# A change to a kernel

A Trainium2 kernel in raw Bass. Each change is traced through the code before it is run; then its result is given, and at the end why.

## The inputs

From the reference program:

~~~python
D_MODEL = 1024
BATCH = 1
SEQ = 256
DEPTH = 1
DEC_BATCH = 1
DEC_SEQ = 2048
PAST_LEN = 128
GRID_W = 64
EPS = 1e-6
N_HEADS = 8
N_KV_HEADS = 2
HEAD_DIM = 64
D_ATTN = N_HEADS * HEAD_DIM
D_KV = N_KV_HEADS * HEAD_DIM
Q_BLOCK = 128
ROPE_THETA = 10000.0
SSM_HEADS = 8
SSM_HEAD_DIM = 64
D_SSM = SSM_HEADS * SSM_HEAD_DIM
SSM_STATE = 64
SSM_GROUPS = 2
CONV_K = 5
CHUNK = 128
D_XBC = D_SSM + 2 * SSM_GROUPS * SSM_STATE
D_MIX = D_ATTN + D_SSM
D_IN_PROJ = D_ATTN + 2 * D_KV + D_SSM + D_XBC + 2 * SSM_HEADS
N_EGROUPS = 4
EXPERTS_PER_GROUP = 8
N_EXPERTS = N_EGROUPS * EXPERTS_PER_GROUP
TOP_K = 2
D_EXPERT = 512
MOE_BLOCK = 128
N_MOD = 6
kernel_name = "hymba_axial_gqa_bissd_hmoe_encoder"
~~~

The reference program's inputs, by name, type and shape:

~~~text
x_prompt: float32 [1, 256, 1024]
x_sample: float32 [1, 2048, 1024]
c_prompt: float32 [1, 1024]
c_sample: float32 [1, 1024]
w_ada: float32 [1, 1024, 6144]
b_ada: float32 [1, 6144]
norm1_g: float32 [1, 1024]
w_in: float32 [1, 1024, 2064]
q_norm_g: float32 [1, 64]
k_norm_g: float32 [1, 64]
attn_out_g: float32 [1, 512]
conv_w: float32 [1, 5, 1, 768]
conv_b: float32 [1, 768]
a_log: float32 [1, 2, 8]
dt_bias: float32 [1, 2, 8]
d_skip: float32 [1, 8]
ssm_norm_g: float32 [1, 512]
w_out: float32 [1, 1024, 1024]
norm2_g: float32 [1, 1024]
w_rg: float32 [1, 1024, 4]
b_rg: float32 [1, 4]
w_re: float32 [1, 4, 1024, 8]
b_re: float32 [1, 4, 8]
w1: float32 [1, 32, 1024, 512]
w3: float32 [1, 32, 1024, 512]
w2: float32 [1, 32, 512, 1024]
final_g: float32 [1024]
~~~

## The kernel

This version passes the check below. Parts that the changes do not touch are left out, as marked.

~~~python
import itertools
import math
from contextlib import ExitStack
import numpy as np
import concourse.bass as bass
from concourse import mybir
F32 = mybir.dt.float32
I32 = mybir.dt.int32
F32R = mybir.dt.float32r
ALU = mybir.AluOpType
ACT = mybir.ActivationFunctionType
AX = mybir.AxisListType
P = 128
D = 1024
KC = D // P
S_PROMPT, S_SAMPLE = 256, 2048
T = S_PROMPT + S_SAMPLE
NT = T // P
NT0 = S_PROMPT // P
ST = 256
NST = T // ST
HD = 64
NH, NKV = 8, 2
# ... lines 24 to 37 left out
NG, EG = 4, 8
NE = NG * EG
# ... lines 40 to 42 left out
MOD_FIRST, MOD_LAST, MOD_PART = 2 * D, 5 * D, 512
MOD_SIDE = 3
# ... lines 45 to 48 left out
def wait_alone(eng, sem, value, passed):
    if isinstance(value, int):
        wait(eng, sem, value)
    else:
        eng.wait_ge(sem, value)
        eng.sem_inc(passed, 1)
class Tally:
    def __init__(self, eng, sem):
        self.eng, self.sem, self.base, self.n = eng, sem, 0, 0
# ... lines 58 to 60 left out
    def link(self, instruction):
        self.done(instruction)
        self.eng.wait_ge(self.sem, self.base + self.n)
    def here(self):
        return self.base + self.n
    def at(self, base):
        self.base, self.n = base, 0
def rows_of(vector, n, length, offset=0):
    return bass.AP(tensor=vector.tensor, offset=offset, ap=[[0, n], [1, length]])
def mod_cols(start, j):
    return slice(start + j * MOD_PART, start + (j + 1) * MOD_PART)
def side_rows(j):
    return slice(j % MOD_SIDE * 32, j % MOD_SIDE * 32 + 2)
def setup_phase(nc, I, S, R):
    ctx = ExitStack()
    with ctx:
        def sb(name, shape, dt=F32):
            return ctx.enter_context(nc.sbuf_tensor(name, shape, dt))
        def sem(name):
            return ctx.enter_context(nc.semaphore(name))
        NV = 16 + 8 + 8 + TAPS * XC + XC + 4 + 4
        HALF, SIDES = MOD_PART // 2, 2
# ... lines 83 to 85 left out
        NJ = MOD_FIRST // MOD_PART
        wada = sb("w_ada_tiles", [P, 3, KC, MOD_PART])
        mod = sb("b_ada_and_mod", [P, NJ, HALF])
# ... lines 89 to 96 left out
        mod_ready, mod_done, mod_turned = sem("mod_ready"), sem("mod_done"), sem("mod_turned")
# ... lines 98 to 104 left out
        def _(sp):
            at = 0
            for src in ("c_prompt", "c_sample", "norm1_g", "norm2_g", "conv_w", "conv_b", "attn_out_g", "ssm_norm_g"):
# ... lines 108 to 112 left out
                sp.dma_start(rows[at:at + n, :], flat.rearrange("(r p) -> r p", p=P)).then_inc(rows_in, 16)
# ... lines 114 to 117 left out
            def load_ada(j):
                if j >= 3:
                    sp.wait_ge(mod_ready, j - 2)
                sp.dma_start(wada[:, j % 3], wv[:, :, mod_cols(0, j)]).then_inc(w_in_sem[j % 3], 16)
            load_ada(0)
            for h in range(SIDES):
                src = bass.AP(tensor=I["b_ada"].tensor, offset=h * HALF, ap=[[0, 2], [MOD_PART, NJ], [1, HALF]])
                sp.dma_start(mod[side(h), :, :], src).then_inc(bada_in, 16)
# ... lines 126 to 133 left out
            sp.dma_start(S["w_ada_ahead"][:, :, :], wv[:, 0:KC // 2, mod_cols(MOD_FIRST, 0)]).then_inc(S["ada_ahead_in"], 16)
# ... lines 135 to 140 left out
        def _(pe):
            def turn_x(j):
                pe.wait_ge(S["xhat_ready"], j + 1)
                for k in range(KC):
                    last = nc.tensor.transpose(ps_x[:, j, k, :], xhat[:, j, k * P:(k + 1) * P], S["ident"][:, :])
                last.then_inc(S["x_turned"], 1)
            def modulate(j):
                pe.wait_ge(w_in_sem[j % 3], 16 * (j // 3 + 1))
                wait(pe, mod_done, SIDES * (j - 1))
# ... lines 150 to 153 left out
                last.then_inc(mod_ready, 1)
            def turn_mod(j):
                pe.wait_ge(mod_done, SIDES * (j + 1))
# ... lines 157 to 184 left out
        def _(dve):
# ... lines 186 to 193 left out
            for j in range(NJ):
                dve.wait_ge(mod_ready, j + 1)
                for h in range(SIDES):
                    nc.vector.tensor_tensor(mod[side(h), j, :], ps_m[side(h), j % 2, 0:HALF], mod[side(h), j, :], ALU.add).then_inc(mod_done, 1)
            dve.wait_ge(mod_turned, NJ)
# ... lines 199 to 218 left out
def input_phase(nc, I, S, R):
    ctx = ExitStack()
    with ctx:
        def sb(name, shape, dt=F32):
            return ctx.enter_context(nc.sbuf_tensor(name, shape, dt))
        def sem(name):
            return ctx.enter_context(nc.semaphore(name))
# ... lines 226 to 243 left out
        consts_in, pool_zero = sem("consts_in"), sem("pool_zero")
# ... lines 245 to 258 left out
        def _(sp):
            def load_x(s):
                for j in range(2):
                    wait_alone(sp, xhat_ready, s * 2 - 1 + j, S["passed"])
                    sp.dma_start(x[:, j, :], I["x_sample"][0, bass.ds((s - 1) * ST + j * P, P), :]).then_inc(x_in[j], 16)
            sp.dma_start(rope[:, :, :, :], I["const_rope"]).then_inc(consts_in, 16)
            for h0, n, name in ((0, NH, "q_norm_g"), (NH, NKV, "k_norm_g")):
                src = bass.AP(tensor=I[name].tensor, offset=0, ap=[[0, P], [0, n], [1, HD]])
                sp.dma_start(gain[:, h0:h0 + n, :], src).then_inc(consts_in, 16)
            for s, p, g in steps(sp):
# ... lines 269 to 271 left out
                for j in range(2):
                    rows = bass.ds(s * ST + j * P, P)
                    wait_alone(sp, z_staged, s * 2 + j + 1, S["passed"])
                    sp.dma_start(R["z"][rows, :], zs[:, j, :]).then_inc(z_out[j], 16)
                    wait_alone(sp, q_staged, s * 2 + j + 1, S["passed"])
                    sp.dma_start(R["qT"][:, :, rows], qTs[:, :, :]).then_inc(q_out, 16)
                wait_alone(sp, conv_ready, s + 2, S["passed"])
                col = (s - 1) * ST + (CONV_BASE[1] - 2) if g else CONV_BASE[0] - 2
                sp.dma_start(conv_rows[:, :, bass.ds(col, ST)], conv[:, :, :]).then_inc(conv_stored, 16)
# ... lines 281 to 285 left out
            sp.wait_ge(conv_stored, 16 * NST)
            sp.wait_ge(q_out, 16 * NT)
            for j in range(2):
                sp.wait_ge(z_out[j], 16 * NST)
# ... lines 290 to 341 left out
        def _(pe):
            w = S["w_in"]
            def turn_x(s, j):
                pe.wait_ge(xhat_ready, s * 2 + j + 1)
                wait(pe, n1_ready, s * 2 + j)
                for k in range(KC):
                    last = nc.tensor.transpose(ps_x[:, k, :], xhat[:, j, k * P:(k + 1) * P], S["ident"][:, :])
                last.then_inc(x_turned, 1)
            def project(p, j, r, parts):
                at = 0
                for c0, n in parts:
                    for k in range(KC):
                        last = nc.tensor.matmul(ps_o[:, r, at:at + n], n1T[:, p, k, j * P:(j + 1) * P], w[:, k, c0:c0 + n],
                                                start=(k == 0), stop=(k == KC - 1))
                    at += n
# ... lines 357 to 364 left out
            def turn_qk(s, j):
                wait_alone(pe, qr_ready, s * 2 + j + 1, S["passed"])
                wait_alone(pe, q_staged, s * 2 + j, S["passed"])
# ... lines 368 to 370 left out
                wait_alone(pe, k_kept, s * 2 + j, S["passed"])
# ... lines 372 to 374 left out
            def weights(s, n):
                if isinstance(s, int) and s == 0:
                    pe.wait_ge(S["w_in_loaded"][n], 16 * len(W_IN_PARTS[n]))
            for s, p, g in steps(pe):
# ... lines 379 to 388 left out
                    wait(pe, z_staged, s * 2 + 1) if j else wait(pe, raw_ready, s * 3)
                    weights(s, 2)
                    project(p, j, 2, W_IN_PARTS[2])
                weights(s, 3)
# ... lines 393 to 402 stand in the diff
        @block.vector
        def _(dve):
            own = Tally(dve, dve_own)
            split = Tally(dve, kq_own)
# ... lines 407 to 413 left out
            def heads(s, g, j):
# ... lines 415 to 429 left out
                for part, half, fn in zip(parts, (0, 1, 1, 0), (0, 1, 0, 1)):
                    table = rope[:, bass.ds(t, 1), fn, :].rearrange("p o (a d) -> p o a d", a=2).to_broadcast([P, NQK, 2, HD // 4])
                    last = nc.vector.tensor_tensor(part, halves[:, :, :, half, :], table, ALU.mult)
                own.link(last)
                nc.vector.tensor_tensor(out[:, :, :, 0, :], parts[0], parts[1], ALU.subtract)
                nc.vector.tensor_tensor(out[:, :, :, 1, :], parts[2], parts[3], ALU.add).then_inc(qr_ready, 1)
            def keep_qk(s, j):
# ... lines 437 to 439 left out
                nc.vector.tensor_tensor(qTs[HD:P, :, :].bitcast(F32R), ps_q[0:HD, :, :], qTs[0:HD, :, :], ALU.subtract).then_inc(q_staged, 1)
                dve.wait_ge(k_turned, s * 2 + j + 1)
                cols = bass.ds(s * ST + j * P, P)
                nc.vector.tensor_scalar(S["kT1"][0:HD, :, cols], ps_k[0:HD, 0:NKV, :], 1.0, None, ALU.mult)
                split.link(nc.vector.tensor_scalar(S["kT2"][0:HD, :, cols], ps_k[0:HD, 0:NKV, :], 1.0, None, ALU.mult))
                nc.vector.tensor_tensor(S["kT2"][HD:P, :, cols], ps_k[0:HD, 0:NKV, :], S["kT2"][0:HD, :, cols].bitcast(F32),
                                        ALU.subtract).then_inc(k_kept, 1)
# ... lines 447 to 459 left out
            dve.wait_ge(consts_in, 48)
# ... lines 461 to 495 left out
def attention_phase(nc, I, S, R, g):
# ... lines 497 to 504 left out
    HALF = KT // 2
    NS = NKV * HALF
    SLOTS = 8 if g else 4
    NJ = 0 if g else (MOD_LAST - MOD_FIRST) // MOD_PART
# ... lines 509 to 513 left out
    with ctx:
        def sb(name, shape, dt=F32):
            return ctx.enter_context(nc.sbuf_tensor(f"{name}_{g}", shape, dt))
        def sem(name):
            return ctx.enter_context(nc.semaphore(f"{name}_{g}"))
        qm = sb("q_for_max", [P, 2, NH, P], F32R)
        qh = sb("q_rounded_twice", [P, 2, NH, P], F32R)
        ql = sb("q_rest_and_max", [HD + NH, 2, NH, P], F32R)
        mx = sb("part_max", [P, 2, NH, H])
        nm = sb("neg_max", [P, 2, NH])
        pf = sb("probs", [P, SLOTS, 2 * W])
        acc = sb("prob_sums", [P, 2 * W]) if HALF > 1 else None
# ... lines 526 to 534 stand in the diff
        fold = sb("fold_halves", [P, HD])
        ones = sb("two_ones", [P, 2])
        ob = sb("attn_rows", [P, 2, NH, HD])
        ps_m = ctx.enter_context(nc.psum_tensor(f"ps_max_{g}", [P, 2, 512], F32))
        ps_s = ctx.enter_context(nc.psum_tensor(f"ps_scores_{g}", [P, 2, 1024], F32))
# ... lines 540 to 547 left out
        def is_last(t):
            return isinstance(t, int) and t == NQ - 1
        def load_scan(sp):
            for name in ("dt_bias", "a_log", "d_skip"):
                sp.dma_start(S[name][:, :], rows_of(I[name], P, S[name].shape[1])).then_inc(S["ssm_smalls"], 16)
            sp.dma_start(S["masks"][:, :, :], I["const_masks"]).then_inc(S["ssm_smalls"], 16)
            rows = R["conv"].rearrange("(c p) t -> p c t", p=P)
# ... lines 555 to 559 left out
        def late(t, p, step, delay):
            back = -((step - delay) // NS) if step < delay else 0
            n = step - delay + back * NS
            if n >= NS or (isinstance(t, int) and t - back < 0):
# ... lines 564 to 570 left out
        def _(sp):
            def load(dst, t, hi, done):
                rows = slice(0, HD) if hi else slice(HD, P)
                sp.dma_start(dst.bitcast(F32), R["qT"][rows, :, bass.ds((t + first) * P, P)]).then_inc(done, 16)
# ... lines 575 to 577 left out
            def load_q(t, p):
                for r in (slice(0, HD), slice(HD, P)):
                    load(qh[r, p, :, :], t, True, q_in[p])
                load(ql[0:HD, p, :, :], t, False, q_in[p])
# ... lines 582 to 596 stand in the diff
                    wait_alone(sp, m_scores, (t + 1) * NM, S["passed"])
                    load_for_max(t + 2, p)
                if not (isinstance(t, int) and t == 0):
                    wait_alone(sp, o_taken, t * NKV, S["passed"])
                    sp.dma_start(R["mix"][bass.ds((t + first - 1) * P, P), 0:NH * HD],
                                 ob[:, 1 - p, :, :].rearrange("p h d -> p (h d)")).then_inc(stored[1 - p], 16)
            sp.wait_ge(o_taken, NQ * NKV)
# ... lines 604 to 614 stand in the diff
            def maximum(t, p, n):
                h, part = divmod(n, H)
                if n == 0:
                    pe.wait_ge(qm_in[p], (t - p) * 16 + 32)
# ... lines 619 to 655 left out
            def follow(t, p, step):
                if at := late(t, p, step, D_PV):
                    weigh(*at)
                if (at := late(t, p, step, D_TURN)) and last_of_group(at[2]):
                    turn(at[0], at[2] // HALF)
# ... lines 661 to 676 left out
            for n in range(NJ // MOD_SIDE):
                pe.wait_ge(ada_in[n], 16 * MOD_SIDE)
# ... lines 679 to 681 left out
                for k in range(KC):
                    for j in range(n * MOD_SIDE, (n + 1) * MOD_SIDE):
                        at = j * KC + k - KC // 2
                        w = wada[:, at, :] if at >= 0 else S["w_ada_ahead"][:, k, :]
                        last = nc.tensor.matmul(ps_s[side_rows(j), n, 0:MOD_PART], S["csilu"][:, k, :], w, start=(k == 0), stop=(k == KC - 1))
                last.then_inc(mod_ready, 1)
        @block.scalar
        def _(act):
# ... lines 690 to 696 left out
            def follow(t, p, step):
                if (at := late(t, p, step, D_OT)) and last_of_group(at[2]):
                    kv = at[2] // HALF
                    act.wait_ge(pv_done, at[0] * NS + at[2] + 1)
                    wait(act, o_turned, (at[0] - 1) * NKV + kv + 1)
# ... lines 702 to 709 left out
        def _(dve):
# ... lines 711 to 722 left out
            def add(t, p, n):
                kv, group, at = n // HALF, t * NKV + n // HALF, n % HALF
                whole = acc[:, :] if HALF > 1 else pf[:, slot(p, n), :]
                if HALF == 1 or at > 0:
                    dve.wait_ge(exp_done, t * NS + n + 1)
                if at == 1:
                    wait(dve, acc_ready, group)
                    nc.vector.tensor_tensor(acc[:, :], pf[:, slot(p, n - 1), :], pf[:, slot(p, n), :], ALU.add).then_inc(acc_done, 2)
                elif at > 1:
                    dve.wait_ge(acc_done, t * NS + n)
                    nc.vector.tensor_tensor(acc[:, :], acc[:, :], pf[:, slot(p, n), :], ALU.add).then_inc(acc_done, 1)
                if at == HALF - 1:
# ... lines 735 to 746 left out
            def follow(t, p, step):
                if at := late(t, p, step, D_ADD):
                    add(*at)
                if (at := late(t, p, step, D_OUT)) and last_of_group(at[2]):
                    take(at[0], at[1], at[2] // HALF)
# ... lines 752 to 755 left out
            for t, p in query_tiles(dve, NQ):
                for n in range(NS):
                    if not is_last(t):
# ... lines 759 to 761 left out
                    if n == ROW_STEP and not is_last(t):
                        spread_max(t + 1, 1 - p)
            for step in AFTER_LAST:
                follow(NQ - 1, 1, step)
            for j in range(NJ):
# ... lines 767 to 773 stand in the diff
def ssm_phase(nc, I, S, R):
    ctx = ExitStack()
    H, N2, W = SSM_H, 2 * SSM_H, D_SSM
    GW = W // SSM_G
    HG = SSM_H // SSM_G
    ACS, EA, DT, DTDE, CD, NACS = range(6)
    with ctx:
        def sb(name, shape, dt=F32):
            return ctx.enter_context(nc.sbuf_tensor(name, shape, dt))
        def sem(name):
            return ctx.enter_context(nc.semaphore(name))
# ... lines 785 to 815 left out
        def _(gp):
# ... lines 817 to 819 left out
            def split_c(c, p):
                wait_alone(gp, turned, c - 1, S["passed"])
# ... lines 822 to 825 left out
            def diag_sums(c, d):
                wait_alone(gp, bc_ready, c * 2 + d - 1, S["passed"])
# ... lines 828 to 831 left out
            def scale_x(c, p):
                wait_alone(gp, xt_ready, c + 1, S["passed"])
                wait_alone(gp, sm_ready, c + 1, S["passed"])
                wait_alone(gp, y_ready, c - 1, S["passed"])
# ... lines 836 to 855 left out
        def _(act):
# ... lines 857 to 874 left out
            def copy_chunk(c, p):
                wait_alone(act, turned, c - 1, S["passed"])
                wait_alone(act, yof_ready, c - 1, S["passed"])
# ... lines 878 to 894 left out
            def keep_back(c):
                wait_alone(act, st_ready, c + 1, S["passed"])
# ... lines 897 to 974 left out
        def _(dve):
# ... lines 976 to 1012 left out
            def stage(c, p):
                wait(dve, xd_ready, c - 1)
                wait(dve, e_ready, c * 2 - 2)
                nc.vector.tensor_scalar(sm[:, p], stats[:, bass.ds(c, 1), :, :].rearrange("p o k h -> p (o k) h"), 1.0, None, ALU.mult).then_inc(sm_ready, 1)
# ... lines 1017 to 1056 left out
def back_phase(nc, I, S, R):
# ... lines 1058 to 1062 left out
    with ctx:
        def sb(name, shape, dt=F32):
            return ctx.enter_context(nc.sbuf_tensor(name, shape, dt))
        def sem(name):
            return ctx.enter_context(nc.semaphore(name))
# ... lines 1068 to 1084 left out
        def _(sp):
# ... lines 1086 to 1090 left out
            for k in range(NT):
                sp.wait_ge(gated, k + 1)
                sp.dma_start(R["mix"][chunk(k) * P:(chunk(k) + 1) * P, W:2 * W], ym[:, k % SLOTS, :]).then_inc(stored[k % SLOTS], 16)
# ... lines 1094 to 1157 left out
def output_phase(nc, I, S, R):
    ctx = ExitStack()
    with ctx:
        def sb(name, shape, dt=F32):
            return ctx.enter_context(nc.sbuf_tensor(name, shape, dt))
        def sem(name):
            return ctx.enter_context(nc.semaphore(name))
        NR = NG + NE
        w = S["w_out"]
        wr = sb("router_w", [P, KC, NR])
        br = sb("router_b", [P, NR])
        gate = sb("gate1_rows", [P, 2, D])
        a2 = sb("scale2_rows", [P, 2, D])
        s2 = sb("shift2_rows", [P, 2, D])
        g2 = sb("norm2_row", [P, D])
# ... lines 1173 to 1178 left out
        wh = sb("w_out_rounded", [P, KC, D], F32R)
        wl = sb("w_out_rest", [P, KC, D], F32R)
# ... lines 1181 to 1183 left out
        junk = S["x_and_B"][:, KC * D + D:KC * D + 2 * D]
        st = sb("mix_stat", [P, 2, 3, 3])
        hs = sb("h_stat", [P, 2, 3])
        ps_m = ctx.enter_context(nc.psum_tensor("ps_mixT", [P, KC, P], F32))
# ... lines 1188 to 1194 stand in the diff
        h_ready, hs_ready, n2_ready, n_turned, nT_ready, r_ready, r_taken = (
            sem(n) for n in ("h_ready", "hs_ready", "n2_ready", "n_turned", "nT_ready", "r_ready", "r_taken"))
        act_own, dve_own = sem("act_own_o"), sem("dve_own_o")
        block = ctx.enter_context(nc.Block())
        SPANS = ((0, 512), (512, 768), (768, 1024))
        def is_last(t):
            return isinstance(t, int) and t == NT - 1
        def before_last(t):
            return isinstance(t, int) and t >= NT - 2
        def group(t):
            return 0 if isinstance(t, int) and t < NT0 else 1
# ... lines 1206 to 1212 stand in the diff
                src = I["x_sample"][0, bass.ds((t - NT0) * P, P), :] if group(t) else I["x_prompt"][0, t * P:(t + 1) * P, :]
                sp.dma_start(x[:, p, :], src).then_inc(x_in[p], 16)
            load_mix(0, 0)
            for name, at in (("attn_out_g", 0), ("ssm_norm_g", 512)):
                sp.dma_start(gains[:, at:at + 512], rows_of(I[name], P, 512)).then_inc(gains_in, 16)
            load_mix(1, 1)
            load_x(0, 0)
            sp.dma_start(g2[:, :], rows_of(I["norm2_g"], P, D)).then_inc(consts_in, 16)
# ... lines 1221 to 1237 stand in the diff
                wait_alone(sp, n2_ready, t + 1, S["passed"])
                sp.dma_start(R["n2"][rows, :], n2[:, p, :]).then_inc(n2_out[p], 16)
            for p in range(2):
                sp.wait_ge(h_out[p], 16 * NT // 2)
                sp.wait_ge(n2_out[p], 16 * NT // 2)
        @block.scalar
        def _(act):
            own = Tally(act, act_own)
            def mix_rms(t, p):
                act.wait_ge(m_in[p], (t - p) * 8 + 16)
# ... lines 1248 to 1256 left out
                act.wait_ge(n_turned, t + 1)
                act.activation(n2T[:, p], ps_n[:, :, :], ACT.Copy).then_inc(nT_ready, 1)
            def round_mT(t, p):
                act.wait_ge(m_turned, t + 1)
# ... lines 1261 to 1266 stand in the diff
            act.wait_ge(S["w_out_loaded"], 16)
            for k in range(KC):
                act.activation(wh[:, k, :], w[:, k, :], ACT.Copy).then_inc(wh_ready, 1)
            for t, p in query_tiles(act, NT):
                own.at(2 + t * 2 - (1 if is_last(t) else 0))
                if not is_last(t):
                    round_mT(t + 1, 1 - p)
                if not before_last(t):
                    mix_rms(t + 2, p)
                if not (isinstance(t, int) and t == 0):
                    take_n2T(t - 1, 1 - p)
                h_rms(t, p)
            take_n2T(NT - 1, 1)
        @block.tensor
        def _(pe):
            def turn_mix(t, p):
# ... lines 1283 to 1287 left out
                last.then_inc(m_turned, 1)
# ... lines 1289 to 1301 left out
            def project(t, p):
                pe.wait_ge(mTh_ready, t + 1)
                pe.wait_ge(mTl_ready, t)
                if isinstance(t, int) and t == 1:
                    pe.wait_ge(wh_ready, KC)
                    pe.wait_ge(wl_ready, KC)
                wait(pe, o_taken, t)
                for n in range(2):
                    for k in range(KC):
                        cols = slice(n * 512, (n + 1) * 512)
                        nc.tensor.matmul(ps_o[:, cols], mTh[:, p, k, :], wh[:, k, cols], start=(k == 0), stop=False)
                        nc.tensor.matmul(ps_o[:, cols], mTh[:, p, k, :], wl[:, k, cols], start=False, stop=False)
                        last = nc.tensor.matmul(ps_o[:, cols], mTl[:, p, k, :], wh[:, k, cols], start=False, stop=(k == KC - 1))
# ... lines 1315 to 1325 stand in the diff
                first = isinstance(t, int) and t == 0
                if not is_last(t):
                    turn_mix(t + 1, 1 - p)
                if first:
                    project_first()
                else:
                    project(t, p)
                if not first:
                    turn_n2(t - 1, 1 - p)
                if not (isinstance(t, int) and t < 2):
                    route(t - 2, p)
            turn_n2(NT - 1, 1)
# ... lines 1338 to 1340 left out
        def _(dve):
# ... lines 1342 to 1348 left out
            def rest_mT(t, p):
                dve.wait_ge(mTh_ready, t + 1)
                nc.vector.tensor_tensor(mTl[:, p], ps_m[:, :, :], mTh[:, p].bitcast(F32), ALU.subtract).then_inc(mTl_ready, 1)
# ... lines 1352 to 1358 left out
            def norm2(t, p, g):
# ... lines 1360 to 1363 left out
                own.link(nc.vector.scalar_tensor_tensor(n2[:, p, :], h[:, p, :], hs[:, p, 2:3], a2[:, g, :], ALU.mult, ALU.mult))
                nc.vector.tensor_tensor(n2[:, p, :], n2[:, p, :], s2[:, g, :], ALU.add).then_inc(n2_ready, 1)
            def take_logits(t):
                dve.wait_ge(r_ready, t + 1)
                nc.vector.tensor_tensor(S["logits"][:, bass.ds(t, 1), :], ps_r[:, 0:NR].rearrange("p (o n) -> p o n", o=1),
                                        br[:, :].rearrange("p (o n) -> p o n", o=1), ALU.add).then_inc(r_taken, 1)
# ... lines 1370 to 1390 stand in the diff
            take_logits(NT - 2)
            take_logits(NT - 1)
def load_weights(sp, I, S, e, j, names, done):
    for name in names:
        src = I[name][0, bass.ds(e, 1), :, :].rearrange("o (k p) n -> p (o k) n", p=P)
# ... lines 1396 to 1398 left out
def route_phase(nc, I, S, R):
    ctx = ExitStack()
    NR = NG + NE
    MB = TABLE_BLOCKS
    NJ = (6 * D - MOD_LAST) // MOD_PART
    with ctx:
        def sb(name, shape, dt=F32):
            return ctx.enter_context(nc.sbuf_tensor(name, shape, dt))
        def sem(name):
            return ctx.enter_context(nc.semaphore(name))
# ... lines 1409 to 1411 left out
        gk = sb("group_key", [P, 6, NT, NG])
        g1 = sb("group_scalars", [P, 12, NT])
        ek = sb("expert_key", [P, 8, NT, EG])
        big = sb("route_big", [P, 5, NT, NE])
        pre = sb("tile_prefix", [P, NT + 1, NE])
        ex = sb("expert_counts", [P, 6, NE])
        exi = sb("expert_counts_int", [P, 2, NE], I32)
# ... lines 1419 to 1423 left out
        fl = sb("expert_used", [P, 5, NE])
# ... lines 1425 to 1431 left out
        wada = sb("w_ada_last", [P, NJ, KC, MOD_PART])
        mod_row = sb("mod_last", [P, MOD_PART])
        bada = sb("b_ada_last", [P, MOD_PART])
# ... lines 1435 to 1440 left out
        ada_in, mod_ready, mod_done = (sem(n) for n in ("ada_last_in", "mod_last_ready", "mod_last_done"))
# ... lines 1442 to 1455 left out
        def _(sp):
            sp.dma_start(rank_w[:, :], I["const_rank"]).then_inc(loaded, 16)
            sp.dma_start(ones[:, :], I["const_masks"][:, 2, :]).then_inc(loaded, 16)
            sp.dma_start(tables[:, :], rows_of(I["const_tables"], P, 12 + MB + P)).then_inc(loaded, 16)
            for j in range(NJ):
                cols = mod_cols(MOD_LAST, j)
                sp.dma_start(bada[side_rows(j), :], rows_of(I["b_ada"], 2, MOD_PART, cols.start)).then_inc(ada_in, 16)
# ... lines 1463 to 1480 left out
        def _(act):
# ... lines 1482 to 1485 left out
            for j in range(NJ):
                act.wait_ge(mod_done, j + 1)
                act.dma_start(R["mod"][:, mod_cols(MOD_LAST, j)], mod_row[side_rows(j), :]).then_inc(S["mod_out"], 16)
            act.wait_ge(S["mod_out"], 16 * NJ)
        @block.tensor
        def _(pe):
# ... lines 1492 to 1503 left out
            pe.wait_ge(ada_in, 32 * NJ)
# ... lines 1505 to 1507 left out
            last.then_inc(mod_ready, 1)
# ... lines 1509 to 1514 left out
        def _(dve):
# ... lines 1516 to 1529 left out
            V.tensor_tensor(gk[:, 2], lg, over(g1[:, 0, :], NG), ALU.subtract).then_inc(both, 1)
# ... lines 1531 to 1538 left out
            V.tensor_tensor(g1[:, 5, :], g1[:, 2, :], g1[:, 1, :], ALU.subtract).then_inc(both, 1)
# ... lines 1540 to 1586 left out
            V.tensor_copy(S["first_block"][0:1, 0:NE], ps_w[0:1, P:P + NE]).then_inc(tables_ready, 1)
# ... lines 1588 to 1605 left out
            dve.wait_ge(mod_ready, 1)
            dve.wait_ge(ada_in, 32 * NJ)
            for j in range(NJ):
                V.tensor_tensor(mod_row[side_rows(j), :], ps_g[side_rows(j), :], bada[side_rows(j), :], ALU.add).then_inc(mod_done, 1)
# ... lines 1610 to 1626 left out
def expert_phase(nc, I, S, R):
    ctx = ExitStack()
    MB = MAX_BLOCKS
    PIECES, RING, PW = 12, 4, 2048
    UP_END, DOWN_END = (3, 7), (9, 11)
    with ctx:
        def sb(name, shape, dt=F32):
            return ctx.enter_context(nc.sbuf_tensor(name, shape, dt))
        def sem(name):
            return ctx.enter_context(nc.semaphore(name))
# ... lines 1637 to 1644 left out
        wh = sb("weights_rounded", [P, RING, PW], F32R)
        wl = sb("weights_rest", [P, RING, PW], F32R)
# ... lines 1647 to 1673 left out
        def _(sp):
# ... lines 1675 to 1677 left out
            with sp.Fori(1, NE // 2) as i:
                for j in range(2):
                    before = sp.value_load(S["first_block"][0:1, bass.ds(i * 2 + j - 1, 1)], min_val=0, max_val=MB + 1)
                    e = sp.value_load(S["turn_expert"][0:1, bass.ds(i * 2 + j, 1)], min_val=0, max_val=NE - 1)
                    wait_alone(sp, up_split, before + 1, S["passed"])
                    wait_alone(sp, up_in[j], i * 32, S["passed"])
                    load_weights(sp, I, S, e, j, ("w1", "w3"), up_in[j])
                    wait_alone(sp, down_split, before + 1, S["passed"])
                    wait_alone(sp, down_in[j], i * 16, S["passed"])
                    load_weights(sp, I, S, e, j, ("w2",), down_in[j])
            for j in range(2):
                sp.wait_ge(up_in[j], 16 * NE)
                sp.wait_ge(down_in[j], 16 * NE // 2)
        @block.gpsimd
        def _(gp):
            n = pairs(gp)
            def gather(b, j, turn):
                wait_alone(gp, xg_in[j], turn * 16, S["passed"])
                nc.gpsimd.tensor_copy(idx[:, j, :].rearrange("p (a o) -> p a o", a=1), table[:, bass.ds(b, 1), :]).then_inc(idx_ready, 1)
                wait_alone(gp, idx_ready, b + 1, S["passed"])
                wait_alone(gp, turned, b * 2 - 2, S["passed"])
                gp.indirect_dma_start(xg[:, j, :], None, R["n2"], bass.IndirectOffsetOnAxis(ap=idx[:, j, 0:1], axis=0)).then_inc(xg_in[j], 16)
            def scatter(b, j, turn):
                nc.gpsimd.tensor_copy(didx[:, j, :].rearrange("p (a o) -> p a o", a=1), table[:, bass.ds(b, 1), :]).then_inc(didx_ready, 1)
                wait_alone(gp, didx_ready, b + 1, S["passed"])
                wait_alone(gp, y_taken, b * 2 + 4, S["passed"])
# ... lines 1704 to 1717 left out
            for j in range(2):
                wait_alone(gp, xg_in[j], n * 16 + (32 - 16 * j), S["passed"])
        @block.tensor
        def _(pe):
# ... lines 1722 to 1767 left out
            with pe.Fori(0, n) as i:
                b0, b1 = i * 2, i * 2 + 1
# ... lines 1770 to 1782 left out
                turn_h(b1, 1)
                down(b0, 0, i, 9)
                down(b1, 1, i, 10)
                down(b1, 1, i, 11)
                turn(b1 + 2, 1, 0, i + 1)
        @block.scalar
        def _(act):
            n = pairs(act)
            def of_block(b):
                return [table_value(act, b, k, lo, hi) for k, lo, hi in ((0, 0, 1), (1, 1, NE // 2), (2, 1, NE // 2))]
            def round_weights(i, s, buf):
                if isinstance(i, int) and s == 0:
                    act.wait_ge(up_in[0], 32)
                elif s % PIECES in (0, 4):
                    for j in range(2):
                        wait_alone(act, up_in[j], buf[1 + j] * 32, S["passed"])
                if s % PIECES in (8, 10):
                    for j in range(2):
                        wait_alone(act, down_in[j], buf[1 + j] * 16, S["passed"])
                wait_alone(act, used, i * PIECES + s + 1, S["passed"])
                act.activation(split_piece(wh, s), raw_piece(s, buf[0]), ACT.Copy).then_inc(hi_done, 1)
            def round_x(b, j, r):
                act.wait_ge(turned, b * 2 + r + 1)
                act.activation(xh[:, j, r * 4:r * 4 + 4, :], ps_x[:, :, :], ACT.Copy).then_inc(xh_done, 1)
# ... lines 1807 to 1822 left out
            round_x(0, 0, 0)
            round_x(0, 0, 1)
            with act.Fori(0, n) as i:
                b0, b1 = i * 2, i * 2 + 1
                round_x(b1, 1, 0)
                buf0 = of_block(b0)
# ... lines 1829 to 1836 stand in the diff
                round_weights(i, 8, buf0)
                round_x(b0 + 2, 0, 0)
                round_weights(i, 9, buf0)
                round_h(b0, 0)
                round_weights(i, 10, buf1)
                round_x(b0 + 2, 0, 1)
                silu(b1, 1, i, UP_END[1])
# ... lines 1844 to 1846 left out
                round_h(b1, 1)
# ... lines 1848 to 1850 left out
                take_y(b1, 1, i, 10)
                round_weights(i, 14, after)
                take_y(b1, 1, i, 11)
        @block.vector
        def _(dve):
# ... lines 1856 to 1858 left out
            def rest_weights(i, s, buf):
                dve.wait_ge(hi_done, i * PIECES + s + 1)
                nc.vector.tensor_tensor(split_piece(wl, s), raw_piece(s, buf), split_piece(wh, s).bitcast(F32), ALU.subtract).then_inc(lo_done, 1)
            def release(i, s, split):
                wait_alone(dve, lo_done, i * PIECES + s + 1, split)
            def rest_x(b, j, r):
                dve.wait_ge(xh_done, b * 2 + r + 1)
                part = slice(r * 4, r * 4 + 4)
                nc.vector.tensor_tensor(xl[:, j, part, :], ps_x[:, :, :], xh[:, j, part, :].bitcast(F32), ALU.subtract).then_inc(xl_done, 1)
# ... lines 1868 to 1870 left out
            def rest_h(b, j):
                dve.wait_ge(hh_done, b + 1)
                nc.vector.tensor_tensor(hl[:, j], ps_h[:, :, :], hh[:, j].bitcast(F32), ALU.subtract).then_inc(hl_done, 1)
# ... lines 1874 to 1880 left out
            rest_x(0, 0, 0)
            rest_x(0, 0, 1)
            with dve.Fori(0, n) as i:
                b0, b1 = i * 2, i * 2 + 1
                buf0, buf1, after = buffer_of(b0), buffer_of(b1), buffer_of(b0 + 2)
                rest_x(b1, 1, 0)
# ... lines 1887 to 1894 stand in the diff
                gate(b0, 0)
                rest_weights(i, 8, buf0)
                rest_x(b0 + 2, 0, 0)
                rest_weights(i, 9, buf0)
# ... lines 1899 to 1901 left out
                rest_x(b0 + 2, 0, 1)
                gate(b1, 1)
                rest_weights(i, 11, buf1)
                release(i, DOWN_END[1], down_split)
                rest_h(b1, 1)
# ... lines 1907 to 1911 left out
def combine_phase(nc, I, S, R, O):
    ctx = ExitStack()
    RING = 6
    with ctx:
        def sb(name, shape, dt=F32):
            return ctx.enter_context(nc.sbuf_tensor(name, shape, dt))
        def sem(name):
            return ctx.enter_context(nc.semaphore(name))
# ... lines 1920 to 1927 left out
        consts_in = sem("consts_in_c")
# ... lines 1929 to 1937 left out
        def _(sp):
            def load(t):
                wait(sp, gated, t - RING + 1)
                for k in range(2):
                    sp.dma_start(y[:, t % RING, k, :], R["y"][t * P + k * T:(t + 1) * P + k * T, :]).then_inc(y_in[t % RING], 16)
                wait(sp, res_ready, t - RING + 1)
                sp.dma_start(h[:, t % RING, :], R["h"][t * P:(t + 1) * P, :]).then_inc(h_in[t % RING], 16)
            load(0)
            sp.wait_ge(S["mod_out"], 16 * (6 * D - MOD_LAST) // MOD_PART)
            for g in range(2):
                sp.dma_start(gate[:, g, :], rows_of(R["mod"], P, D, (g * 6 + 5) * D)).then_inc(consts_in, 16)
            sp.dma_start(fg[:, :], rows_of(I["final_g"], P, D)).then_inc(consts_in, 16)
# ... lines 1950 to 1960 left out
        def _(gp):
            gp.wait_ge(consts_in, 48)
# ... lines 1963 to 1980 left out
        def _(dve):
# ... lines 1982 to 1986 left out
            for t in range(NT):
# ... lines 1988 to 1993 left out
                if t == 0:
                    dve.wait_ge(consts_in, 48)
# ... lines 1996 to 2010 left out
def program(nc, I, O):
    R = {name: nc.dram_tensor(f"scratch_{name}", shape, dt).ap() for name, shape, dt in (
        ("mod", (2, 6 * D), F32), ("qT", (P, NH, T), F32), ("z", (T, 512), F32), ("conv", (D_XBC, CONV_W), F32),
        ("mix", (T, D), F32), ("h", (T, D), F32), ("n2", (T, D), F32),
        ("y", (2 * T, D), F32))}
    S = {}
    keep = ExitStack()
    with keep:
        def sb(name, shape, dt=F32, stack=keep, side=None):
            S[name] = stack.enter_context(nc.sbuf_tensor(name, shape, dt, side=side))
        S["passed"] = keep.enter_context(nc.semaphore("passed"))
        S["pool_dma"] = {n: keep.enter_context(nc.semaphore(n)) for n in (
# ... lines 2023 to 2030 left out
        sb("dt_raw", [P, NT, 2 * SSM_H], stack=early, side="right")
        mixer = ExitStack()
        with mixer:
            sb("kT1", [HD + NH, NKV, T], F32R, stack=mixer)
# ... lines 2035 to 2040 stand in the diff
                S["w_in_loaded"] = [first.enter_context(nc.semaphore(f"w_in_loaded{n}")) for n in range(len(W_IN_PARTS))]
                sb("x", [P, 2, D], stack=first)
                sb("xhat", [P, 2, D], stack=first)
                sb("norm_stat", [P, 2, 3], stack=first)
                sb("n1T", [P, 2, KC, ST], stack=first)
                S["x_in"] = [first.enter_context(nc.semaphore(f"x_in{j}")) for j in range(2)]
                for name in ("xhat_ready", "x_turned", "n1_ready"):
                    S[name] = first.enter_context(nc.semaphore(name))
                setup_phase(nc, I, S, R)
                input_phase(nc, I, S, R)
            attention_phase(nc, I, S, R, 0)
            out, scan = ExitStack(), ExitStack()
            sb("logits", [P, NT, NG + NE], stack=early, side="right")
            sb("x_and_B", [P, (XC - 1) * T], stack=out, side="right")
            sb("cT", [P, T], stack=scan, side="right")
            sb("masks", [P, 4, P], stack=scan, side="right")
            for name, width in (("dt_bias", 2 * SSM_H), ("a_log", 2 * SSM_H), ("d_skip", SSM_H)):
                sb(name, [P, width], stack=scan, side="right")
            S["ssm_in"] = [scan.enter_context(nc.semaphore(f"ssm_in{c}")) for c in range(XC)]
            S["ssm_smalls"] = scan.enter_context(nc.semaphore("ssm_smalls"))
            attention_phase(nc, I, S, R, 1)
        with out:
            S["w_out"] = S["x_and_B"][:, 0:KC * D].rearrange("p (k n) -> p k n", k=KC)
            S["w_out_loaded"] = out.enter_context(nc.semaphore("w_out_loaded"))
            with scan:
                sb("stats", [P, NT, 6, 2 * SSM_H], stack=scan)
                sb("back_states", [P, NT, D_SSM // SSM_G], stack=scan)
                sb("y", [P, NT, D_SSM], stack=scan)
                ssm_phase(nc, I, S, R)
                back_phase(nc, I, S, R)
            clear_released(nc)
            output_phase(nc, I, S, R)
# ... lines 2073 to 2075 left out
        sb("first_block", [P, 2 * NE], I32)
        sb("turn_expert", [P, NE], I32)
        S["mod_out"] = keep.enter_context(nc.semaphore("mod_last_out"))
        experts = ExitStack()
        with experts:
            sb("w13", [P, 2, 2, KC * DE], stack=experts)
            sb("w2", [P, 2, FC * D], stack=experts)
            for name in ("up_in", "down_in"):
                S[name] = [experts.enter_context(nc.semaphore(f"expert_{name}{j}")) for j in range(2)]
            with early:
                route_phase(nc, I, S, R)
            expert_phase(nc, I, S, R)
        combine_phase(nc, I, S, R, O)
def shape_constants():
# ... lines 2090 to 2092 left out
    rope = np.stack([np.cos(ang), np.sin(ang)], 1).astype(np.float32)
# ... lines 2094 to 2102 left out
def kernel(**inputs):
# ... lines 2104 to 2109 left out
    I = {name: nc.dram_tensor(f"in_{name}", a.shape, mybir.dt.from_np(a.dtype), kind="ExternalInput").ap()
         for name, a in arrays.items()}
    O = {"prompt": nc.dram_tensor("out_prompt", (1, S_PROMPT, D), F32, kind="ExternalOutput").ap(),
         "sample": nc.dram_tensor("out_sample", (1, S_SAMPLE, D), F32, kind="ExternalOutput").ap()}
# ... lines 2114 to 2116 left out
~~~

## The check

Each version is built for the chip and then run in the instruction-level simulator with its race detector on. The run must end, and the outputs must be finite and agree with the reference within bounds. A version can fail by a data race, a semaphore race, a deadlock, NaN or inf, wrong values, a read of memory that it has not written, or a refusal by the build. The simulator fills memory that was never written with NaN and refuses most reads of bytes that still belong to an earlier tile. The race detector takes semaphore waits and drains, with what follows from them, as order. Queue order serves between TensorE's matmuls and transposes, except in the row-tile case below; on another engine it does not order a compute instruction's write after an earlier compute instruction's read, whatever the distance. It also counts as data races, when nothing orders them, two engines on one PSUM bank and 32-partition quadrant, reads included; two matmuls from different row tiles of one tiling mode into one bank and quadrant; and two Pool instructions in which different Q7 cores both read or both write the same 16 partitions, the cores being counted from each operand's start partition. A wait on an engine's compute instruction covers its earlier compute instructions. Most reads of SBUF or PSUM bytes last written under another tensor's name are refused, padding included.

## Change 1, to the kernel above

~~~diff
--- before.py
+++ after.py
@@ -393,10 +393,11 @@
                 pe.wait_ge(q_taken, s * 2 + 2)
                 project_xbc(s, p, 0)
                 turn_qk(s, 1)
+                if not (isinstance(s, int) and s == NST - 1):
+                    turn_x(s + 1, 0)
                 pe.wait_ge(k_taken, s * 2 + 2)
                 project_xbc(s, p, 1)
                 if not (isinstance(s, int) and s == NST - 1):
-                    turn_x(s + 1, 0)
                     turn_x(s + 1, 1)
                 pe.wait_ge(z_staged, s * 2 + 2)
                 project_xbc(s, p, 2)
@@ -526,9 +527,9 @@
         if NJ:
             wada = sb("w_ada_rest", [P, NJ * KC - KC // 2, MOD_PART])
             bada = sb("b_ada_rest", [P, NJ // MOD_SIDE, MOD_PART])
-            mrow = sb("mod_row_rest", [P, NJ // MOD_SIDE, MOD_PART])
+            mrow = S["mod_row_rest"]
             ada_in, bada_in = [sem(f"ada_rest_in{n}") for n in range(NJ // MOD_SIDE)], sem("b_ada_rest_in")
-            mod_ready, mod_done, mod_out = sem("mod_rest_ready"), sem("mod_rest_done"), sem("mod_rest_out")
+            mod_ready = sem("mod_rest_ready")
         accf = sb("prob_sums_folded", [P, NKV, GQ, P])
         oT = sb("attn_T", [P, NKV, GQ, P])
         den = sb("denominators", [P, NKV, GQ])
@@ -582,15 +583,18 @@
             load_for_max(0, 0)
             load_q(0, 0)
             load_for_max(1, 1)
+            load_q(1, 1)
             if g:
                 load_scan(sp)
+                for j in range((MOD_LAST - MOD_FIRST) // MOD_PART):
+                    sp.dma_start(R["mod"][:, mod_cols(MOD_FIRST, j)], S["mod_row_rest"][side_rows(j), j // MOD_SIDE, :]).then_inc(S["mod_rest_out"], 16)
             wv = I["w_ada"].rearrange("l (k p) n -> p (l k) n", p=P)
             for j in range(NJ):
                 sp.dma_start(bada[side_rows(j), j // MOD_SIDE, :], rows_of(I["b_ada"], 2, MOD_PART, MOD_FIRST + j * MOD_PART)).then_inc(bada_in, 16)
                 k0 = 0 if j else KC // 2
                 sp.dma_start(wada[:, j * KC + k0 - KC // 2:(j + 1) * KC - KC // 2, :], wv[:, k0:, mod_cols(MOD_FIRST, j)]).then_inc(ada_in[j // MOD_SIDE], 16)
             for t, p in query_tiles(sp, NQ):
-                if not is_last(t):
+                if not is_last(t) and not (isinstance(t, int) and t == 0):
                     wait_alone(sp, scores, t * NS, S["passed"])
                     load_q(t + 1, 1 - p)
                 if not (isinstance(t, int) and t >= NQ - 2):
@@ -604,11 +608,8 @@
             sp.dma_start(R["mix"][(NQ + first - 1) * P:(NQ + first) * P, 0:NH * HD], ob[:, 1, :, :].rearrange("p h d -> p (h d)")).then_inc(stored[1], 16)
             for p in range(2):
                 sp.wait_ge(stored[p], 16 * NQ // 2)
-            for j in range(NJ):
-                sp.wait_ge(mod_done, j + 1)
-                sp.dma_start(R["mod"][:, mod_cols(MOD_FIRST, j)], mrow[side_rows(j), j // MOD_SIDE, :]).then_inc(mod_out, 16)
-            if NJ:
-                sp.wait_ge(mod_out, 16 * NJ)
+            if g:
+                sp.wait_ge(S["mod_rest_out"], 16 * (MOD_LAST - MOD_FIRST) // MOD_PART)
         @block.tensor
         def _(pe):
             kT1, kT2 = S["kT1"], S["kT2"]
@@ -767,7 +768,7 @@
                 dve.wait_ge(mod_ready, j // MOD_SIDE + 1)
                 dve.wait_ge(bada_in, 16 * NJ)
                 nc.vector.tensor_tensor(mrow[side_rows(j), j // MOD_SIDE, :], ps_s[side_rows(j), j // MOD_SIDE, 0:MOD_PART],
-                                        bada[side_rows(j), j // MOD_SIDE, :], ALU.add).then_inc(mod_done, 1)
+                                        bada[side_rows(j), j // MOD_SIDE, :], ALU.add)
         @block.gpsimd
         def _(gp):
             gp.memset(ones[:, :], 1.0).then_inc(ones_ready, 1)
@@ -1188,7 +1189,7 @@
         ps_n = ctx.enter_context(nc.psum_tensor("ps_n2T", [P, KC, P], F32))
         ps_o = ctx.enter_context(nc.psum_tensor("ps_out", [P, D], F32))
         ps_r = ctx.enter_context(nc.psum_tensor("ps_router", [P, 512], F32))
-        consts_in, gains_in = sem("consts_in_o"), sem("mix_gain_in")
+        consts_in, gains_in, router_in = sem("consts_in_o"), sem("mix_gain_in"), sem("router_in")
         m_in, x_in, h_out, n2_out = ([sem(f"{n}{j}") for j in range(2)] for n in ("m_in", "res_in", "h_out", "n2_out"))
         rms_ready, mn_ready, m_turned, o_ready, o_taken = (sem(n) for n in ("mix_rms_ready", "mn_ready", "m_turned", "o_ready", "o_taken_o"))
         mTh_ready, mTl_ready, wh_ready, wl_ready = (sem(n) for n in ("mT_rounded_ready", "mT_rest_ready", "w_out_rounded_ready", "w_out_rest_ready"))
@@ -1206,7 +1207,6 @@
         @block.sync
         def _(sp):
             def load_mix(t, p):
-                wait_alone(sp, m_turned, t - 1, S["passed"])
                 sp.dma_start(m[:, p, :], R["mix"][bass.ds(t * P, P), :]).then_inc(m_in[p], 16)
             def load_x(t, p):
                 wait_alone(sp, h_ready, t - 1, S["passed"])
@@ -1221,17 +1221,16 @@
             for g in range(2):
                 for dst, k in ((gate, 2), (s2, 3), (a2, 4)):
                     sp.dma_start(dst[:, g, :], rows_of(R["mod"], P, D, (g * 6 + k) * D)).then_inc(consts_in, 16)
+            load_x(1, 1)
             with nc.allow_non_contiguous_dma(reason="router weights, a few columns each"):
-                sp.dma_start(wr[:, :, 0:NG], I["w_rg"].rearrange("l (k p) n -> p (l k) n", p=P)).then_inc(consts_in, 16)
+                sp.dma_start(wr[:, :, 0:NG], I["w_rg"].rearrange("l (k p) n -> p (l k) n", p=P)).then_inc(router_in, 16)
                 for g in range(NG):
-                    sp.dma_start(wr[:, :, NG + g * EG:NG + (g + 1) * EG], I["w_re"][0, g].rearrange("(k p) n -> p k n", p=P)).then_inc(consts_in, 16)
-            sp.dma_start(br[:, 0:NG], rows_of(I["b_rg"], P, NG)).then_inc(consts_in, 16)
-            sp.dma_start(br[:, NG:NR], rows_of(I["b_re"], P, NE)).then_inc(consts_in, 16)
+                    sp.dma_start(wr[:, :, NG + g * EG:NG + (g + 1) * EG], I["w_re"][0, g].rearrange("(k p) n -> p k n", p=P)).then_inc(router_in, 16)
+            sp.dma_start(br[:, 0:NG], rows_of(I["b_rg"], P, NG)).then_inc(router_in, 16)
+            sp.dma_start(br[:, NG:NR], rows_of(I["b_re"], P, NE)).then_inc(router_in, 16)
             for t, p in query_tiles(sp, NT):
-                if not is_last(t):
+                if not is_last(t) and not (isinstance(t, int) and t == 0):
                     load_x(t + 1, 1 - p)
-                if not before_last(t):
-                    load_mix(t + 2, p)
                 rows = bass.ds(t * P, P)
                 wait_alone(sp, h_ready, t + 1, S["passed"])
                 sp.dma_start(R["h"][rows, :], h[:, p, :]).then_inc(h_out[p], 16)
@@ -1261,6 +1260,8 @@
                 wait(act, o_ready, t - 1)
                 dst = mT_first[:, :, :] if isinstance(t, int) and t == 0 else mTh[:, p]
                 act.activation(dst, ps_m[:, :, :], ACT.Copy).then_inc(mTh_ready, 1)
+                if not before_last(t):
+                    act.dma_start(m[:, p, :], R["mix"][bass.ds((t + 2) * P, P), :]).then_inc(m_in[p], 16)
             mix_rms(0, 0)
             mix_rms(1, 1)
             round_mT(0, 0)
@@ -1315,11 +1316,12 @@
                 last.then_inc(o_ready, 1)
             def route(t, p):
                 pe.wait_ge(nT_ready, t + 1)
+                if isinstance(t, int) and t == 0:
+                    pe.wait_ge(router_in, 16 * (NG + 3))
                 wait(pe, r_taken, t)
                 for k in range(KC):
                     last = nc.tensor.matmul(ps_r[:, 0:NR], n2T[:, p, k, :], wr[:, k, :], start=(k == 0), stop=(k == KC - 1))
                 last.then_inc(r_ready, 1)
-            pe.wait_ge(consts_in, 16 * 14)
             pe.wait_ge(S["w_out_loaded"], 16)
             turn_mix(0, 0)
             for t, p in query_tiles(pe, NT):
@@ -1370,21 +1372,23 @@
             dve.wait_ge(gains_in, 32)
             norm_mix(0, 0)
             norm_mix(1, 1)
-            dve.wait_ge(consts_in, 16 * 14)
-            for g in range(2):
-                last = nc.vector.scalar_tensor_tensor(a2[:, g, :], a2[:, g, :], 1.0, g2[:, :], ALU.add, ALU.mult)
-            own.link(last)
             for t, p in query_tiles(dve, NT):
-                own.at(3 + t * 3 - (1 if is_last(t) else 0))
+                own.at((2 if isinstance(t, int) and t == 0 else 3) + t * 3 - (1 if is_last(t) else 0))
+                if isinstance(t, int) and t == 0:
+                    for k in range(KC):
+                        dve.wait_ge(wh_ready, k + 1)
+                        nc.vector.tensor_tensor(wl[:, k, :], w[:, k, :], wh[:, k, :].bitcast(F32), ALU.subtract).then_inc(wl_ready, 1)
                 if not is_last(t):
                     rest_mT(t + 1, 1 - p)
                 if not before_last(t):
                     norm_mix(t + 2, p)
                 if isinstance(t, int) and t == 0:
-                    for k in range(KC):
-                        dve.wait_ge(wh_ready, k + 1)
-                        nc.vector.tensor_tensor(wl[:, k, :], w[:, k, :], wh[:, k, :].bitcast(F32), ALU.subtract).then_inc(wl_ready, 1)
+                    dve.wait_ge(consts_in, 16 * 7)
                 residual(t, p, group(t))
+                if isinstance(t, int) and t == 0:
+                    for g in range(2):
+                        last = nc.vector.scalar_tensor_tensor(a2[:, g, :], a2[:, g, :], 1.0, g2[:, :], ALU.add, ALU.mult)
+                    own.link(last)
                 if not (isinstance(t, int) and t < 2):
                     take_logits(t - 2)
                 norm2(t, p, group(t))
@@ -1829,8 +1833,8 @@
                 round_weights(i, 3, buf0)
                 buf1 = of_block(b1)
                 round_weights(i, 4, buf1)
+                round_x(b1, 1, 1)
                 round_weights(i, 5, buf1)
-                round_x(b1, 1, 1)
                 round_weights(i, 6, buf1)
                 round_weights(i, 7, buf1)
                 silu(b0, 0, i, UP_END[0])
@@ -1887,8 +1891,8 @@
                 rest_weights(i, 3, buf0)
                 release(i, UP_END[0], up_split)
                 rest_weights(i, 4, buf1)
+                rest_x(b1, 1, 1)
                 rest_weights(i, 5, buf1)
-                rest_x(b1, 1, 1)
                 rest_weights(i, 6, buf1)
                 rest_weights(i, 7, buf1)
                 release(i, UP_END[1], up_split)
@@ -2035,6 +2039,8 @@
             sb("kT2", [P, NKV, T], F32R, stack=mixer)
             sb("v", [P, NT, NKV * HD], stack=mixer)
             sb("w_ada_ahead", [P, KC // 2, MOD_PART], stack=mixer)
+            sb("mod_row_rest", [P, (MOD_LAST - MOD_FIRST) // MOD_PART // MOD_SIDE, MOD_PART], stack=mixer)
+            S["mod_rest_out"] = mixer.enter_context(nc.semaphore("mod_rest_out"))
             S["ada_ahead_in"] = mixer.enter_context(nc.semaphore("ada_ahead_in"))
             with ExitStack() as first:
                 sb("w_in", [P, KC, D_PROJ], stack=first)
~~~

### Trace

1. The diff, in order.
 - Input phase, TensorE: `turn_x(s + 1, 0)` moves ahead of `pe.wait_ge(k_taken, s * 2 + 2)`. It touches `ps_x`, `xhat_ready`, `n1_ready` and `x_turned`.
 - Attention: `mrow` becomes `S["mod_row_rest"]`; `mod_done` and the local `mod_out` go away.
 - Attention, SP: `load_q(1, 1)` comes before the loop, and the six `R["mod"]` stores move to phase g=1 with `S["mod_rest_out"]`.
 - Output phase: `router_in` splits off from `consts_in`; `load_x(1, 1)` moves up; the reloads of `m` in the loop move from SP to ScalarE, inside `round_mT`.
 - Output, VectorE: the `wl` split moves first in t=0, and the `a2` product follows `residual`.
 - Experts: `round_x(b1, 1, 1)` and `rest_x(b1, 1, 1)` move ahead of piece 5.
 - Program: `mod_row_rest` and `mod_rest_out` join the `mixer` stack.

2. Input move. `turn_x(s+1, 0)` waits for `xhat_ready` 2s+3 and `n1_ready` 2s+2. For s=0 these are 3 and 2; for s=4, 11 and 10; s=8 is skipped by the guard. The n1 count belongs to tile (s,1), whose transposes were issued earlier. Could xhat for s+1 depend on work behind the new position? The ScalarE and VectorE loops are left out, so a cycle is neither shown nor excluded.

3. Shape and rows of `mod_row_rest`. (5120-2048)//512 = 6 parts, over 3 gives 2, so [128, 2, 512] as before. For g=0, j=0..5 writes rows 0:2, 32:34 and 64:66 of slots 0 and 1. The DMA in g=1 reads exactly those rows under the same name, so nothing unwritten is read. The final wait is 16*3072//512 = 96, which equals six DMAs of 16.

4. What orders those VectorE writes before the g=1 DMA? The add lost its `.then_inc(mod_done, 1)`, so only the end of the g=0 `nc.Block()` separates them. The Block's exit is not printed. A drain with a barrier there would cover the add, since a drain waits for the engine to go idle; this stays a small residual risk. The tile lives until `mixer` closes, after the wait for 96.

5. Space: 4096 bytes per partition are added while setup is live. Printed tiles: `kT1` 18432, `kT2` 18432, `v` 9216, `w_ada_ahead` 8192, `mod_row_rest` 4096, `x` 8192, `xhat` 8192, `norm_stat` 24, `n1T` 16384, `w_ada_tiles` 3*8*512*4 = 49152, `b_ada_and_mod` 4*256*4 = 4096. With `dt_raw` 18*16*4 = 1152 and `w_in` at 2064 columns = 66048 (`D_PROJ` taken from `D_IN_PROJ`), the sum is 211608. The limit per the Trainium skill's SBUF page is about 208 KiB = 212992. That leaves 1384.

6. What else must fit there: `ident` at 512, `rows` with 128 columns at 512, and `csilu` at 64 bring 212696, with 296 left. The turned vectors and modulation columns are in lines left out and could need more than that. The total cannot be closed: a build refusal is a real possibility, not a finding. In g=0 attention the sum is unchanged, because the tile only moves.

7. `load_q(1, 1)`. Slot 1 of `qh` and `ql[0:HD]` has no earlier user in the block, and it increments `q_in[1]`, apart from `q_in[0]`. The loop skips t=0, so tile 1 is loaded once; t=1 then waits for `scores` NS before loading tile 2. The counts are unchanged.

8. Output constants. `g2` plus six rows makes 7, matching `16 * 7`. The router has 1 + 4 + 2 = 7 DMAs, and NG + 3 = 7. `take_logits` reads `br` without its own wait, but waits `r_ready`, whose matmuls follow TensorE's `router_in` wait. That chain covers `br`. `load_x(1, 1)` had a threshold of 0 anyway, and its place in the loop is skipped.

9. VectorE in output. `own.at` is 2 at t=0. The three links of an ordinary trip plus the `a2` link give 6, and t=1 starts at 3+3 = 6. `a2` is linked before `norm2` reads it. The `wl` split waits only for `wh_ready`, which ScalarE produces before its loop; `w` has arrived because ScalarE waited `w_out_loaded`. No cycle appears.

10. Reload of `m`: is the slot free? ScalarE issues it after `act.wait_ge(m_turned, t + 1)`, and the old SP wait for tile t+2 was also `m_turned` t+1. `mix_rms(t+2)` comes one trip later than the `round_mT(t)` that issued its load. The write-after-read order holds.

11. Does the guard stop the reload at the right tile? The new line is inside `round_mT(t, p)` under `if not before_last(t)`, and `before_last` returns `isinstance(t, int) and t >= NT - 2`. The loop calls `round_mT(t + 1, 1 - p)`. First trips: t=0 calls tile 1, loading 3. A middle trip, t=8, calls 9, loading 11. With t=16 an int, 17 is guarded.

12. Remaining is t=15. The old guards tested the loop's own t, so tiles 16 and 17 had to be ints and 15 could be a register value. `query_tiles` is left out, but pairs with fixed p and the last pair peeled fit every printed use. Then t=15 is symbolic, t+1=16 is symbolic too, `before_last` gives False, and the DMA reads rows `(16 + 2) * P` = 2304 to 2431. `R["mix"]` is `(T, D)` with T=2304, so the whole read lies past its end. The old SP line reached at most tile 17 there.

13. That DMA is also a load of tile 18 that nothing uses: it overwrites `m[:, 0]` and raises `m_in[0]`, and no printed line waits for it. Even if unchecked, it can be in flight when the phase frees `m`.

14. Experts. Both `round_x(b1, 1, 1)` and `rest_x(b1, 1, 1)` move by one piece, in step. ScalarE now needs `turned` b1*2+2 before it rounds piece 5. Whether TensorE turns that half before using piece 5 is in left-out lines, so it stays open.

15. Weighing. The strongest fault is the reload guard tested on a shifted symbolic index, giving an access to tile 18 of an 18-tile tensor. It depends only on `query_tiles` peeling just the last pair. The space margin in setup would be met earlier as a refusal, but it cannot be totalled. The Block exit and the two unseen reorders rank lower. The forecast is an out-of-bounds access.

Verdict before the run: it reads memory that it has not written, or goes out of bounds (chance of passing: 27 in 100).

### Result

The version was refused by the build.

~~~text
AssertionError: ran out of SBUF while allocating tensor b_ada_and_mod (dt.float32[128, 4, 256]); need 4096B, have 3680B (base=224512, top=228192)
  line 2120, in kernel: program(nc, I, O)
  line 2055, in program: setup_phase(nc, I, S, R)
  line 88, in setup_phase: mod = sb("b_ada_and_mod", [P, NJ, HALF])
  line 78, in sb: return ctx.enter_context(nc.sbuf_tensor(name, shape, dt))
~~~

## Trying a fix

The message says that `b_ada_and_mod`, 4*256*4 = 4096 bytes, finds 228192 - 224512 = 3680, so 416 are missing. Steps 5 and 6 suspected this but could not total it. The change put `mod_row_rest`, 2*512*4 = 4096 bytes, on `mixer` before `setup_phase`, although its first write is in attention g=0. Without it 7776 bytes were free there, and 3680 remained for the tiles behind. The repair has to keep those bytes free until `first` closes and still hold the tile through g=1. Allocating it just before `attention_phase(nc, I, S, R, 0)` does both. Step 12's fault would likely show next: `round_mT(16)` on a loop value reads tile 18. The reload moves to trip t, where `before_last(t)` tests the loop's own t.

~~~diff
--- before.py
+++ after.py
@@ -1261,6 +1261,4 @@
                 dst = mT_first[:, :, :] if isinstance(t, int) and t == 0 else mTh[:, p]
                 act.activation(dst, ps_m[:, :, :], ACT.Copy).then_inc(mTh_ready, 1)
-                if not before_last(t):
-                    act.dma_start(m[:, p, :], R["mix"][bass.ds((t + 2) * P, P), :]).then_inc(m_in[p], 16)
             mix_rms(0, 0)
             mix_rms(1, 1)
@@ -1271,4 +1269,6 @@
             for t, p in query_tiles(act, NT):
                 own.at(2 + t * 2 - (1 if is_last(t) else 0))
+                if not before_last(t):
+                    act.dma_start(m[:, p, :], R["mix"][bass.ds((t + 2) * P, P), :]).then_inc(m_in[p], 16)
                 if not is_last(t):
                     round_mT(t + 1, 1 - p)
@@ -2040,5 +2040,4 @@
             sb("v", [P, NT, NKV * HD], stack=mixer)
             sb("w_ada_ahead", [P, KC // 2, MOD_PART], stack=mixer)
-            sb("mod_row_rest", [P, (MOD_LAST - MOD_FIRST) // MOD_PART // MOD_SIDE, MOD_PART], stack=mixer)
             S["mod_rest_out"] = mixer.enter_context(nc.semaphore("mod_rest_out"))
             S["ada_ahead_in"] = mixer.enter_context(nc.semaphore("ada_ahead_in"))
@@ -2055,4 +2054,5 @@
                 setup_phase(nc, I, S, R)
                 input_phase(nc, I, S, R)
+            sb("mod_row_rest", [P, (MOD_LAST - MOD_FIRST) // MOD_PART // MOD_SIDE, MOD_PART], stack=mixer)
             attention_phase(nc, I, S, R, 0)
             out, scan = ExitStack(), ExitStack()
~~~

Setup regains its old 7776 bytes, and attention g=0 keeps its old sum. Phase g=1 still carries 4096 more, which its printed tiles leave room for. ScalarE has passed `m_turned` t+1 in `round_mT(t)` before trip t reloads that slot, and the loads end at tile 17, before `mix_rms` waits for each. The unseen TensorE order in the experts and in the input phase remains the main risk, so a pass is likelier than not. Chance of passing: 70 in 100.

The patched version failed with a data race.

~~~text
RaceCondition: Single-core race (core 0)
READ(router_w) without proper synchronization with prior op WRITE(router_w) that updates router_in to 16, but this READ only waited on router_in >= 0. The prior op is SDMA packets on HWDGE queue of SP (qSPDynamicHW) engines 0,1,2,3,4,5,6,7,8,9,10,11,12,13,14,15 (#266 on engine 0).
Prior Instruction I-7646 :  SP DMACopy out=[dt.float32@router_w_set:[[288, 128], [36, 8], [1, 4]]] in=[dt.float32@in_w_rg_set:[[4, 128], [512, 8], [1, 4]]] queue=qSPDynamicHW mode=Copy oob_is_err=True cce_op=AluOpType.bypass single_packet=False ant_dge_precooked=True  update:S[router_in]+=16
[cut]
~~~

### A second try, on top of the first

The first try's faults are gone: the build now passes, and a race that the refusal hid shows. The READ of `router_w` by TensorE has waited for `router_in` >= 0 only; the prior WRITE is SP's load of `w_rg`, which raises `router_in` to 16. The change put the count 16*(4+3) = 112 inside `route`, under an int t of 0. The loop calls `route(t - 2, p)`, so tile 0 belongs to trip 2. The peeled first trips are 0 and 1; trip 2 likely has a register index, so `isinstance` is false and the wait is never emitted. A repair needs one wait for 112 before every `route`, on a trip known as int. The end of trip 1 serves, as `project` already does for `wh_ready`. It also covers `br` through `r_ready`.

~~~diff
--- before.py
+++ after.py
@@ -1317,6 +1317,4 @@
             def route(t, p):
                 pe.wait_ge(nT_ready, t + 1)
-                if isinstance(t, int) and t == 0:
-                    pe.wait_ge(router_in, 16 * (NG + 3))
                 wait(pe, r_taken, t)
                 for k in range(KC):
@@ -1335,4 +1333,6 @@
                 if not first:
                     turn_n2(t - 1, 1 - p)
+                if isinstance(t, int) and t == 1:
+                    pe.wait_ge(router_in, 16 * (NG + 3))
                 if not (isinstance(t, int) and t < 2):
                     route(t - 2, p)
~~~

TensorE passes 112 in trip 1, before the loop whose first trip reads `wr`, and the seven DMAs give exactly 112. SP issues them before its own loop and behind no wait on TensorE, since `load_x(1, 1)` has threshold 0, so no cycle arises. `consts_in` has its own wait on VectorE. What remains is a fault that stopped behind this one, chiefly in the expert reorder, whose TensorE order is not printed. Chance of passing: 80 in 100.

The patched version passed the check.

The run confirms that the patched version passes the check; it was not run on a chip. The patch cures both faults shown. The reload move rests on a guess at the left-out `query_tiles`, and no run tested it alone. It gives up part of the overlap: the reload of tile 2 now follows the `wh` roundings, and later ones follow `h_rms` of the trip before. The TensorE wait in trip 1 keeps the `router_in` split. Contrary to the second try, a repair does not need an int trip: an unconditional wait for 112 ahead of TensorE's loop would order the reads of `wr` as well.

## Why change 1 failed

The deciding rule is the allocator's, from the message: a tile must fit between base and top while every longer-lived tile is held. Before the change `mrow` was local to `attention_phase`, allocated after `first` had closed.

The race has a rule of its own: `isinstance(t, int) and t == 0` is decided while the kernel is built, on the value passed in, so a wait under it exists only if tile 0 arrives as a Python int. Before the change `pe.wait_ge(consts_in, 16 * 14)` stood ahead of TensorE's loop and covered `wr` for all trips.

On a chip. The build refuses this version, so no program exists and nothing reaches a chip.

The trace in hindsight. Steps 5 and 6 found the place but stopped short. Step 5's sum of 211608 recounts correctly and leaves 1384 under the skill's 208 KiB. Step 6 added 1088 for `ident`, `rows` and `csilu`, left 296, and called the rest open. The printed `NV = 16 + 8 + 8 + TAPS * XC + XC + 4 + 4` could have been evaluated: with `CONV_K` 5 and `D_XBC` 768, so 6 blocks of 128, it is 76. A turned tile of 76 float32 columns likely takes 304 bytes, more than 296.

Step 15 then ranked a shifted-guard fault above a refusal that would come first. That fault, from steps 11 and 12, was not shown by any run: it rests on how `query_tiles` peels, and the first try moved the reload before the program could be built.

Step 8 accepted the `router_in` wait because its count was right, so its claim that the chain through `r_ready` covers `br` was false too. It did not ask whether the guard inside `route` is ever true, although `route(t - 2, p)` shifts its index just as `round_mT(t + 1, 1 - p)` does. The race showed that the wait was missing.

To carry over. When a change moves a tile to a longer-lived stack, total the bytes in the fullest phase that the new lifetime now covers, and estimate each unprinted tile from printed constants such as `NV`. When the remaining margin is a few hundred bytes and some tiles are still uncounted, rank a refusal by the build ahead of any fault that needs the program to run. When a helper is called with a shifted index, test its `isinstance` guards on the value passed in, for waits as well as for loads.
